# A change to a kernel

A Trainium2 kernel in raw Bass. Each change is traced through the code before it is run; then its result is given, and at the end why.

## The inputs

From the reference program:

~~~python
D_MODEL = 1024
BATCH = 1
SEQ = 256
DEPTH = 2
MIX_WIDTH = D_MODEL
MLA_HEADS = 8
MLA_V = (MIX_WIDTH // 2) // MLA_HEADS
MLA_NOPE = 64
MLA_ROPE = 32
MLA_Q_LORA = D_MODEL // 4
MLA_KV_LORA = D_MODEL // 8
FOX_HEADS = 8
FOX_HEAD_DIM = (MIX_WIDTH // 2) // FOX_HEADS
FOX_W = FOX_HEADS * FOX_HEAD_DIM
IN_SPLITS = (MLA_Q_LORA, MLA_KV_LORA, MLA_ROPE, FOX_W, FOX_W, FOX_W, FOX_HEADS)
IN_COLS = sum(IN_SPLITS)
Q_BLOCK = 128
ROPE_THETA = 10000.0
D_FF = D_MODEL * 7 // 2
N_EXPERTS = 8
TOP_K = 2
EPS = 1e-6
DEPTH_2 = 1
HEAD_DIM = 64
RWKV_HEADS = 8
RWKV_DIM = RWKV_HEADS * HEAD_DIM
LORA_W = 64
LORA_A = 64
LORA_G = 128
RWKV_COLS = 3 * RWKV_DIM + LORA_W + LORA_A + LORA_G
ATTN_PATTERNS = ((128, 1), (512, 4), (2048, 16))
ATTN_HEADS_PER_GROUP = 4
ATTN_HEADS = ATTN_HEADS_PER_GROUP * len(ATTN_PATTERNS)
ATTN_DIM = ATTN_HEADS * HEAD_DIM
ATTN_COLS = 3 * ATTN_DIM
ATTN_OUT_DIM = ATTN_HEADS_PER_GROUP * HEAD_DIM
ROT_DIM = HEAD_DIM // 4
ROPE_THETA_2 = 500000.0
def setup_inputs(seed=0):
    out = dict(first_inputs(seed))
    for name, value in second_inputs(seed + 1).items():
        if name != "x":
            out[name + "_2"] = value
    return out
def setup_inputs(seed=0):
    import zlib
    import numpy as np
    out = dict(_drawn_inputs(seed))
    spreads = {}
    factors = {'q_norm_g': 3.171,
     'norm1_g_2': 2.999,
     'a_gate0_2': 2.722,
     'gn_w_2': 25.458,
     'gn_b_2': 22.396,
     'q_norm_g_2': 6.99,
     'k_norm_g_2': 8.0,
     'b_merge_2': 6.474,
     'b_router_group_2': 33.715,
     'b_router_expert_2': 38.968,
     'norm2_g_2': 7.449}
    for name, (base, spread) in spreads.items():
        noise = np.random.default_rng([zlib.crc32(name.encode()), seed]).standard_normal(out[name].shape)
        drawn = base * np.exp(spread * noise) if base else spread * noise
        out[name] = jnp.asarray(drawn.astype(out[name].dtype))
    for name, factor in factors.items():
        out[name] = (out[name] * factor).astype(out[name].dtype)
    return out
~~~

## The kernel

This version passes the check below. Parts that the changes do not touch are left out, as marked.

~~~python
import itertools
from contextlib import ExitStack, nullcontext
import numpy as np
import concourse.bass as bass
from concourse import mybir
ALU = mybir.AluOpType
ACT = mybir.ActivationFunctionType
F32 = mybir.dt.float32
I32 = mybir.dt.int32
AX = mybir.AxisListType.X
P = 128
D = 1024
DT = D // P
T = 256
TT = T // P
SLOT = 2048
RING, LATE, EXTRA = 14, 2, 4
HEADS = 8
HD = 64
# ... lines 20 to 22 left out
C = 64
# ... lines 24 to 31 left out
    at, out = 0, {}
# ... lines 33 to 39 left out
    at, out = 0, {}
# ... lines 41 to 53 left out
VEC, NVEC = vector_columns()
TAB, NTAB = table_columns()
class Counter:
    def __init__(self, sem):
        self.sem, self.base, self.count = sem, 0, 0
    def up(self, k=1):
        self.count += k
        return self.sem, k
    def at(self, n):
        return self.sem, n + self.base
    def last(self):
        return self.sem, self.base + self.count
# ... lines 66 to 72 left out
class Ring:
    def __init__(self, slots, arrived, used, stream):
        self.slots, self.arrived, self.used, self.stream = slots, arrived, used, stream
        self.landed = [0] * len(slots)
        self.owner = [None] * len(slots)
        self.ordered, self.skipped = 0, 0
class Loads:
    def __init__(self, ring, n, slots=RING, turns=1, order=None):
        assert turns == 1 or n % slots == 0
        self.ring, self.n, self.slots, self.turns = ring, n, slots, turns
        self.first, self.skipped = ring.ordered, ring.skipped
        self.landed, self.owner = list(ring.landed), list(ring.owner)
        self.order = order or list(range(slots))
        for j in range(n * turns):
            p = self.order[j % slots]
            ring.owner[p] = self.first + j
            ring.landed[p] += 1
        ring.ordered += n * turns
    def load(self, sp, j, turn=0):
        p = self.order[j % self.slots]
        at = turn * self.n + (self.first + j)
        if not isinstance(turn, int) or j >= self.slots:
            sp.wait_ge(self.ring.used, at - (self.slots - 1))
        elif self.owner[p] is not None:
            sp.wait_ge(self.ring.used, self.owner[p] + 1)
        sp.dma_start(self.ring.slots[p], self.ring.stream[at + self.skipped]).then_inc(self.ring.arrived[p], 16)
    def head(self, sp):
        for j in range(min(self.slots, self.n)):
            self.load(sp, j)
    def rest(self, sp):
        for j in range(self.slots, self.n):
            self.load(sp, j)
    def ready(self, pe, j, turn=0):
        p = self.order[j % self.slots]
        per = self.n // self.slots if self.turns > 1 else 0
        pe.wait_ge(self.ring.arrived[p], turn * (16 * per) + 16 * (self.landed[p] + j // self.slots + 1))
        return self.ring.slots[p]
    def done(self, j, turn=0):
        return self.ring.used, turn * self.n + (self.first + j + 1)
class Pieces:
    def __init__(self, room, starts, arrived, used, source, widths, follows=None, turned=0):
        self.room, self.starts, self.arrived, self.used, self.source = room, starts, arrived, used, source
        self.widths, self.n, self.follows, self.turned = widths, len(widths), follows, turned
        self.ends = list(itertools.accumulate(widths))
        self.per = self.n // len(arrived)
        assert self.n % len(arrived) == 0
    def place(self, j):
        at = self.starts[j % len(self.starts)]
# ... lines 121 to 129 left out
    def load(self, sp, j, turn=0):
        need = (self.turned + turn) * self.n + self.freed(j)
        if not isinstance(turn, int) or need > 0:
            sp.wait_ge(self.used, need)
        first = self.ends[j] - self.widths[j]
        sp.dma_start(self.place(j), self.source[turn, first * P:self.ends[j] * P].rearrange(
            "(p n) -> p n", p=P)).then_inc(self.arrived[j % len(self.arrived)], 16)
    def head(self, sp):
        for j in range(RING):
            sp.wait_ge(*self.follows.done(j))
            self.load(sp, j)
    def ready(self, eng, j, turn=0):
        at = (self.turned + turn) * (16 * self.per) + 16 * (j // len(self.arrived) + 1)
        eng.wait_ge(self.arrived[j % len(self.arrived)], at)
        return self.place(j)
    def done(self, j, turn=0):
        return self.used, (self.turned + turn) * self.n + (j + 1)
SHARED = {"turned_ready": "flip_out",
          "logits_done": "chain_done", "logits_out": "mid_out",
          "final_ready": "chain_done", "final_used": "mid_out", "rounds_over": "exp_done",
          "squares_added": "row_done", "o_squared": "rot_done", "fin_arrived": "ada_arrived", "y_final": "xg_ready",
          "lat_ready": "hidden_ready", "lat_root": "kk_step", "mixed_ready": "hidden_ready", "lora_done": "chain_done", "lora_out": "mid_out", "inputs_ready": "max_ready",
          "g_done": "z_done", "g_out": "z_out", "keys_ready": "kk_step", "key_squares": "state_out",
          "key_sums": "state_done", "key_roots": "inv_out", "prepared": "forget_step", "bonus_ready": "row_out",
          "bonus_sums": "mask_done", "bonus_out": "mask_out", "rot_out": "turn_out", "outer_ready": "act_step",
# ... lines 155 to 161 stand in the diff
        self.nc, self.dram = nc, dram
        self.counters, self.family = {}, ""
        self.ctx = ctx
        sb = self.persistent
        self.ring = sb("ring", [P, RING, SLOT])
        self.weights = self.new_ring("slot", [self.ring[:, p, :] for p in range(RING)] + [None] * LATE)
        self.used = self.weights.used
        self.xT = sb("x_chan", [P, DT, T])
        self.hT = sb("h_chan", [P, DT, T])
        self.vec = sb("vec_sb", [P, NVEC])
        self.tab = sb("tab_sb", [P, NTAB])
        self.mod = sb("mod", [P, 2, 48])
        self.amp = sb("amp", [P, 2, 2, DT])
        self.rstd = sb("rstd", [P, 4, T])
        self.bank = [ctx.enter_context(nc.psum_tensor(f"bank{i}", [P, 512], F32)) for i in range(8)]
        self.posi = sb("posi", [P, T], I32)
        self.router = {"router1": sb("router1_w", [P, DT, 8])[:, :, :]}
        self.router_b = self.mod[:, 0, 0:36]
    def persistent(self, name, shape, dt=F32):
        return self.ctx.enter_context(self.nc.sbuf_tensor(name, shape, dt))
    def open_late(self, ctx):
        room = ctx.enter_context(self.nc.sbuf_tensor("late", [P, (LATE + EXTRA) * SLOT + 6 * T], F32))
# ... lines 184 to 194 left out
    def new_ring(self, name, slots):
        arrived = [self.ctx.enter_context(self.nc.semaphore(f"{name}_arrived{i}")) for i in range(len(slots))]
        used = self.ctx.enter_context(self.nc.semaphore(f"{name}s_used"))
        return Ring(slots, arrived, used, self.dram["stream"])
    def counter(self, name):
        name = self.family + SHARED.get(name, name)
        if name not in self.counters:
            self.counters[name] = Counter(self.ctx.enter_context(self.nc.semaphore(name)))
        return self.counters[name]
# ... lines 204 to 206 left out
    def v(self, name, i=None):
        s = VEC[name]
        if i is None:
            return self.vec[:, s]
        return self.vec[:, s.start + i:s.start + i + 1]
# ... lines 212 to 218 left out
    def link(ins):
        ins.then_inc(*sig.up())
        eng.wait_ge(*sig.last())
    return link
def keep_warm(k, bank, n):
# ... lines 224 to 234 stand in the diff
                link(mul)
            else:
                mul.then_inc(loads.ring.used, 1)
                dve.wait_ge(*loads.done(j))
ADA_FIRST, ADA_LATE = 8, 12
def dve_bias(k, l, span, link):
    bias = k.vec[:, VEC[f"ada_b{l}"].start + span.start:VEC[f"ada_b{l}"].start + span.stop]
    link(k.nc.vector.tensor_tensor(k.mod[:, l, span], k.mod[:, l, span], bias, ALU.add))
def dve_amp(k, l, n, link):
# ... lines 244 to 275 stand in the diff
            act.wait_ge(*norm.square_used.at(DT))
            norm.act_root(act)
        @block.tensor
        def _(pe):
# ... lines 280 to 295 stand in the diff
        self.k, self.square, self.groups, self.bank = k, square, groups, bank
        self.sq_ready, self.sum_ready = k.counter("squares_ready"), k.counter("sums_ready")
        self.var_ready, self.root_ready = k.counter("var_ready"), k.counter("root_ready")
    def act_squares(self, act):
        at = 0
# ... lines 301 to 304 left out
        k, at = self.k, 0
# ... lines 306 to 312 left out
    def dve_var(self, dve, eps=EPS):
        k = self.k
        for g, (_, _, width) in enumerate(self.groups):
# ... lines 316 to 319 left out
            k.nc.vector.reciprocal(k.rstd[:, g, :], k.rstd[:, g, :]).then_inc(*self.var_ready.up())
# ... lines 321 to 325 left out
class StreamNorm:
    def __init__(self, k, bank):
        self.k, self.bank = k, bank
        self.square_ready, self.square_used = k.counter("square_ready"), k.counter("square_used")
        self.root_ready, self.scaled = k.counter("root_ready"), k.counter("scaled")
        self.squares_added = k.counter("squares_added")
    def act_square(self, act, i, src, scale=1.0):
# ... lines 333 to 340 left out
    def act_own_square(self, act, i, src):
        if i >= 2:
            act.wait_ge(*self.squares_added.at(max(1, i - 2)))
        self.k.nc.scalar.activation(self.k.rstd[:, 1 + i % 2, :], src, ACT.Square).then_inc(*self.square_ready.up())
    def dve_add(self, dve, i):
# ... lines 346 to 348 left out
        rstd = self.k.rstd
        self.k.nc.vector.tensor_tensor(rstd[:, 3, :], rstd[:, 1 + i % 2, :], rstd[:, 1 if i == 1 else 3, :], ALU.add)\
            .then_inc(*self.squares_added.up())
    def pe_sum_last(self, pe):
        ones, rstd = self.k.t("ones"), self.k.rstd
# ... lines 354 to 358 left out
    def act_root(self, act, width=D):
        self.k.nc.scalar.activation(self.k.rstd[:, 0, :], self.bank[:, 0:T], ACT.Sqrt, scale=1.0 / width,
                                    bias=self.k.t("eps")).then_inc(*self.root_ready.up())
# ... lines 362 to 364 left out
    def dve_scale(self, dst, amp, signal):
        for t in range(DT):
            self.k.nc.vector.scalar_tensor_tensor(dst[:, t, :], self.k.xT[:, t, :], amp[:, t:t + 1],
                                                  self.k.rstd[:, 0, :], ALU.mult, ALU.mult).then_inc(*signal.up())
    def act_shift(self, act, dst, shift):
        for t in range(DT):
            act.wait_ge(*self.scaled.at(t + 1))
            self.k.nc.scalar.activation(dst[:, t, :], dst[:, t, :], ACT.Identity, bias=shift[:, t:t + 1])\
                .then_inc(*self.k.counter("h_ready").up())
class TokenNorm(StreamNorm):
    def pe_sums(self, pe):
        rstd, last = self.k.rstd, 1 + (DT - 1) % 2
# ... lines 377 to 386 left out
    def act_token_root(self, inverse):
        self.k.nc.scalar.activation(inverse, self.bank[:, 0:TT], ACT.Sqrt, scale=1.0 / D, bias=self.k.t("eps"))\
            .then_inc(*self.root_ready.up())
    def pe_router(self, pe, weights, bank, tiles, ready):
        R = weights.shape[2]
        for t in tiles:
            pe.wait_ge(*ready.at(t + 1))
            self.k.nc.tensor.matmul(bank[0:R, 0:T], weights[:, t, :], self.k.xT[:, t, :], start=(t == 0),
                                    stop=(t == DT - 1))
# ... lines 396 to 402 stand in the diff
    tile_done, tile_out = S("tile_done"), S("tile_out")
    with ExitStack() as ctx:
        def sb(name, shape, dt=F32):
            return ctx.enter_context(nc.sbuf_tensor(f"{name}{l}", shape, dt))
# ... lines 407 to 415 left out
        oT = k.hT
        sq = score[:, 0, 0:3 * T].rearrange("p (t n) -> p t n", t=3)
        ada_c, ada_product = score[:, 0, D:2 * D], pT[:, 1, :, :].rearrange("p h n -> p (h n)")
        scratch = score[:, 1, :].rearrange("p (t n) -> p t n", t=DT)
# ... lines 420 to 425 stand in the diff
        ends = [n + 1 == len(items) or items[n + 1][1] != items[n][1] for n in range(len(items))]
        def item_done(n):
            return loads.done(items[n][1]) if ends[n] else tile_done.at(n + 1 - sum(ends[:n]))
# ... lines 429 to 431 left out
        with nc.Block() as block:
            @block.sync
            def _(sp):
# ... lines 435 to 443 stand in the diff
                sp.dma_start(qf[64:65, :, :], scratch[0:8, 6, :]).then_inc(*forget_moved.up(16))
                sp.dma_start(kf[96:97, :, :], scratch[0:8, 7, :]).then_inc(*forget_moved.up(16))
                if side is not None:
                    for j in range(2 * side.slots, side.n):
                        side.load(sp, j)
                    for j in range(10, loads.n):
                        sp.wait_ge(*side.done(side.n - side.slots + j - 10))
# ... lines 451 to 459 left out
                nc.gpsimd.memset(kf[64:65, :, :], 1.0).then_inc(*S("pool_step").up())
            @block.tensor
            def _(pe):
# ... lines 463 to 469 stand in the diff
                        w = slot_tiles(w)
                        for t in range(DT):
                            if n == 0:
                                pe.wait_ge(*S("h_ready").at(t + 1))
                            if j < 8:
                                mm = nc.tensor.matmul(b[:, 0:T], w[:, t, i * P:(i + 1) * P], k.hT[:, t, :],
# ... lines 476 to 489 left out
                    mm.then_inc(*((k.used, 1) if ends[n] else tile_done.up()))
                def latent_sums():
                    for g, tiles in enumerate(((0, 1), (2,))):
                        pe.wait_ge(*lat_squares.at(tiles[-1] + 1))
                        for t in tiles:
# ... lines 495 to 521 stand in the diff
                        a(km[0:64, i, :], b[0:64, 0:T], ACT.Copy).then_inc(*tile_out.up())
                    elif kind == "value":
                        a(vm[:, i, :], b[:, :], ACT.Copy).then_inc(*tile_out.up())
                    elif j < 2:
# ... lines 526 to 529 left out
                    elif j < 8:
                        dst, h0, scale = (qf, 2, HD ** -0.5) if j < 4 else (kf, 6, 1.0)
                        h = 2 * (2 * (j - h0) + i)
                        a(dst[0:64, h, :], b[0:64, 0:T], ACT.Copy, scale=scale)
                        a(dst[0:64, h + 1, :], b[64:128, 0:T], ACT.Copy, scale=scale).then_inc(*tile_out.up())
# ... lines 535 to 541 left out
                    if n == 5:
                        act.wait_ge(*lat_var.at(1))
                        a(k.rstd[:, 0:2, :], k.rstd[:, 0:2, :], ACT.Sqrt).then_inc(*lat_root.up())
                    if n == 7:
                        act.wait_ge(*forget_step.at(1))
                        a(e, e, ACT.Exp, scale=-1.0).then_inc(*act_step.up())
                        act.wait_ge(*act_step.last())
                        a(e, e, ACT.Ln, bias=1.0).then_inc(*forget_step.up())
            @block.vector
            def _(dve):
                v = nc.vector
                link = linker(dve, dve_step)
                def modulation(*js):
                    if side is not None:
                        if js[0] == 0:
                            dve.wait_ge(*act_step.at(1))
# ... lines 558 to 564 stand in the diff
                modulation(0, 1)
                dve.wait_ge(*tile_out.at(4))
                link(v.tensor_scalar(z, misc[0:8, :], k.v(f"forget_b{l}")[0:8, :], None, ALU.add))
                link(v.tensor_scalar(lo, z, 0.0, None, ALU.min))
# ... lines 569 to 573 left out
                v.reciprocal(k.rstd[:, 0:2, :], k.rstd[:, 0:2, :]).then_inc(*lat_var.up())
# ... lines 575 to 631 left out
                    mm.then_inc(*(S("tile_done").up() if n % 2 == 0 else (k.used, 1)))
# ... lines 633 to 656 left out
                    dve.wait_ge(*(S("tile_done").at(n // 2 + 1) if n % 2 == 0 else loads.done(10 + n // 2)))
# ... lines 658 to 679 left out
def causal_attention(k, kinds, prob, pT, sums, gains, sq, oT):
    nc = k.nc
    S = k.counter
    units = [(kind, qb, h0) for qb in reversed(range(TT)) for kind in range(2) for h0 in (0, 4)]
    N = len(units)
    scores_done, max_ready, exp_done = S("tile_done"), S("max_ready"), S("exp_done")
# ... lines 686 to 692 left out
    with nc.Block() as block:
        @block.tensor
        def _(pe):
            def scores(u):
                kind, qb, h0 = units[u]
# ... lines 698 to 717 left out
            def values(u):
                kind, qb, h0 = units[u]
# ... lines 720 to 743 left out
        def _(act):
            def exponents(u):
# ... lines 746 to 748 left out
                for i in range(4):
                    if i % 2 == 0:
                        act.wait_ge(*max_ready.at(2 * u + i // 2 + 1))
                    last = nc.scalar.activation(probs[u % 2][:, i, 0:P * (qb + 1)],
                                                pairs[u % 2][i // 2][:, i % 2, 0:P * (qb + 1)], ACT.Exp,
                                                bias=sums[:, u % 2, i:i + 1], accum_out=sums[:, u % 2, 8 + i:9 + i])
# ... lines 755 to 764 left out
            def squares(u):
                kind, qb, h0 = units[u]
# ... lines 767 to 781 left out
        def _(dve):
# ... lines 783 to 799 left out
            def values_out(u):
                kind, qb, h0 = units[u]
# ... lines 802 to 818 left out
def stage_dense(k, l, loads, nxt, norm, nxt_norm):
    nc = k.nc
    S = k.counter
    pairs = chunk_order(FFN_CHUNKS)
    where = {key: j for j, key in enumerate(pairs)}
    silu_done, hidden_ready, hidden_used = S("silu_done"), S("hidden_ready"), S("hidden_used")
    with ExitStack() as ctx:
        def sb(name, shape):
            return ctx.enter_context(nc.sbuf_tensor(name, shape, F32))
        silu = sb("dense_silu", [P, 2, 2, T])
        hidden = sb("dense_hidden", [P, 2, 2, T])
        c_row, product = sb("ada_c", [P, D]), sb("ada_product", [P, D])
# ... lines 831 to 835 left out
        side = Loads(side_ring, own + 24, 3)
        with nc.Block() as block:
            @block.sync
            def _(sp):
# ... lines 840 to 845 left out
                for j in range(loads.slots, loads.n):
                    loads.load(sp, j)
                    done = j - loads.slots + 1
# ... lines 849 to 889 left out
                                mm.then_inc(*S("tile_done").up())
# ... lines 891 to 930 left out
                    dve.wait_ge(*(S("tile_done").at(t // 2 + 1) if t < DT - 2 else loads.done(len(pairs) - 1)))
# ... lines 932 to 937 left out
def stage_route(k, m, norm_gain, shift, norm, loads=None):
    nc = k.nc
    S = k.counter
    E, W, R = m.experts, m.width, m.router_cols
    dve_step, pe_step, act_step = S("dve_step"), S("pe_step"), S("act_step")
    small = m.small
# ... lines 944 to 946 left out
    first = slice(0, max(1, P // W))
# ... lines 948 to 1017 left out
                link(v.tensor_reduce(col("at"), idx, AX, ALU.min))
                link(v.tensor_tensor(hot, iota[:, :, 0:n], col("at").broadcast_to([P, TT, n]), ALU.is_equal))
# ... lines 1020 to 1043 left out
                v.tensor_scalar(col("at"), col("m1"), 0.0, None, ALU.mult).then_inc(*S("logit_step").up())
# ... lines 1045 to 1055 left out
    v, small = k.nc.vector, m.small
    iota, idx, at = spread(k.t("iota")[:, 0:n], TT), small["idx"][:, :, 0:n], small["at"][:, :, :]
# ... lines 1058 to 1066 left out
    def __init__(self, k, m, norm):
        S = k.counter
        self.k, self.m, self.norm = k, m, norm
        self.logits_out, self.logits_turned, self.inverse_ready = S("logits_out"), S("logits_turned"), S("inverse_ready")
        self.tok_turned, self.tok_ready = S("tok_turned"), S("tok_ready")
        self.logit_step, self.exp_done, self.chosen_ready = S("logit_step"), S("exp_done"), S("chosen_ready")
        self.counts_done, self.totals_done, self.fullest_ready = S("counts_done"), S("totals_done"), S("fullest_ready")
        self.turn_banks = [k.bank[i] for i in (2, 3, 6, 7)]
        self.rows = k.rstd[0:m.router_cols, 1, :]
        self.logits = k.bank[1][:, T:T + TT * m.router_cols]
# ... lines 1077 to 1116 left out
        E, R, G, bias = m.experts, m.router_cols, 4, self.k.router_b
# ... lines 1118 to 1142 left out
        v.tensor_scalar(col["at"], col["m1"], 0.0, None, ALU.mult).then_inc(*self.logit_step.up())
# ... lines 1144 to 1156 left out
    small = m.small
# ... lines 1158 to 1171 left out
        last = k.nc.vector.tensor_tensor(own, spread(k.t("iota")[:, 1:W + 1], n), spread_last(m.place[:, t, experts], W),
                                         ALU.is_equal)
# ... lines 1174 to 1230 left out
    def __init__(self, k, m, loads, looped):
        S = k.counter
        self.k, self.m, self.loads, self.looped = k, m, loads, looped
        self.picked, self.xg_ready = S("picked"), S("xg_ready")
        self.silu_done, self.hidden_ready = S("silu_done"), S("hidden_ready")
        self.turned_ready = S("turned_ready")
        self.rows_arrived = None if looped else S("rows_arrived")
        self.y_ready, self.spread_done, self.acc_done = S("y_ready"), S("spread_done"), S("acc_done")
        bank = k.bank
        self.gate_bank, self.up_bank = bank[0:3], bank[3:6]
        self.sum_bank = (bank[6][:, 0:T], bank[6][:, T:2 * T], bank[7][:, 0:T])
        self.gather_bank, self.spread_bank = (bank[3], bank[4]), (bank[5], bank[4])
        self.gate_banks = bank[6:8]
        self.span = (WIDE, NARROW)
        self.tiles = (WIDE // TILE, NARROW // TILE)
        self.blocks = m.width // TILE
# ... lines 1247 to 1267 left out
    def pe_project(self, pe, g, first, banks, width, depth=range(DT)):
# ... lines 1269 to 1434 left out
    def dve_expert(self, dve, g, last, between=None):
# ... lines 1436 to 1456 left out
    v, small, W, E = k.nc.vector, m.small, m.width, m.experts
    at, over, n = small["l"][:, :, :], small["l2"][:, :, :], small["idx"][:, :, :]
# ... lines 1459 to 1470 left out
    S = k.counter
# ... lines 1472 to 1475 left out
    first = more[0]
# ... lines 1477 to 1484 left out
    turns = TT * (m.experts * W // m.block // 4)
# ... lines 1486 to 1653 left out
class LaneWork:
    def __init__(self, k, m, loads, looped):
        S = k.counter
        self.looped = looped
        self.k, self.m, self.loads = k, m, loads
        self.lanes, self.depth, self.per_proj, self.per_half = lane_plan(m.width)
        self.up_end = 2 * self.per_proj
        self.picked, self.xg_ready, self.picks_ready = S("picked"), S("xg_ready"), S("picks_ready")
        self.silu_done, self.hidden_ready = S("silu_done"), S("hidden_ready")
        self.flip_done, self.flip_out = S("flip_done"), S("flip_out")
        self.mask_ready, self.turn_done, self.turn_out = S("mask_ready"), S("turn_done"), S("turn_out")
        self.y_ready, self.spread_done, self.acc_done = S("y_ready"), S("spread_done"), S("acc_done")
        bank = k.bank
        self.gate_bank, self.up_bank, self.flip_bank = bank[2], bank[3], bank[2]
        self.gather_bank, self.spread_bank, self.turn_bank = (bank[5], bank[6]), (bank[4], bank[7]), bank[4]
        self.per_group = self.up_end + 2 * self.per_half
    def at(self, j, g):
        return (j, g) if self.looped else (g * self.per_group + j, 0)
# ... lines 1672 to 1709 left out
    def pe_group(self, pe, g, last=False):
        k, m, loads, W = self.k, self.m, self.loads, self.m.width
# ... lines 1712 to 1765 left out
    def dve_take(self, dve, g, half):
        dve.wait_ge(*self.picked.at(g * 2 + (half + 1)))
        tiles = slice(4 * half, 4 * half + 4)
# ... lines 1769 to 1772 left out
    def dve_group(self, dve, g, last=False):
# ... lines 1774 to 1792 left out
    def dve_collect(self, dve, g, quarters):
        xT = self.k.xT
# ... lines 1795 to 1799 left out
def stage_lanes(k, m, loads, again, family, out, route):
    nc = k.nc
    S = k.counter
    W = m.width
    main = LaneWork(k, m, loads, False)
    G = m.experts // main.lanes
    k.family = family
    more = [LaneWork(k, m, part, True) for part in again]
    first = more[0]
# ... lines 1809 to 1907 left out
class Mixture:
    def __init__(self, k, ctx, name, experts, width, router_name, router_cols, grouped, h_tok=None):
# ... lines 1910 to 1913 left out
        def sb(n, shape, dt=F32):
            return ctx.enter_context(k.nc.sbuf_tensor(f"{name}_{n}", shape, dt))
        E = experts
# ... lines 1917 to 1921 left out
        self.small = {n: sb(n, [P, TT, E]) for n in ("l", "l2", "hot1", "hot2", "idx")}
# ... lines 1923 to 1946 left out
def stage_wide_mixture(k, m, gain, shift, loads, nxt, residual_gate, norm, nxt_norm):
    nc = k.nc
    stage_route(k, m, gain, shift, norm)
    def head(sp):
        for j in range(nxt.slots):
            sp.wait_ge(*loads.done(32 + j, m.experts - 1))
            nxt.load(sp, j)
    family = m.name + "_more_"
    ring = k.new_ring(family + "slot", [k.ring[:, p, :] for p in range(RING - 2, RING)])
# ... lines 1956 to 1959 left out
def stage_mixture(k, m, gain, loads, norm, out):
    m.gain = gain
    family = m.name + "_more_"
    ring = k.new_ring(family + "slot", [k.ring[:, p, :] for p in range(3)])
    again = []
    for r in range(1, -(-T // m.width)):
        ring.skipped = loads.first + loads.skipped - ring.ordered
# ... lines 1967 to 1972 stand in the diff
    return slice(half * HD, half * HD + HD)
def stage_hybrid(k, loads, nxt, nxt_norm):
    nc = k.nc
    with ExitStack() as ctx:
        def sb(name, shape, dt=F32):
            return ctx.enter_context(nc.sbuf_tensor(f"hyb_{name}", shape, dt))
# ... lines 1979 to 2001 left out
def hybrid_front(k, loads, rec, gate, qk, v_tok, dilated, tab2, trig):
    nc = k.nc
    S = k.counter
    mixed, g, v_back = rec.mixed, rec.g, rec.v_back
    r, kx, v_ = mixed[:, 0:4, :], mixed[:, 4:8, :], mixed[:, 8:12, :]
    at, bt, rt, kt = rec.at, rec.bt, rec.rt, rec.kt
# ... lines 2008 to 2014 left out
    angle, turns = k.ring[:, 8, 0:T], k.ring[:, 8, T:2 * T]
# ... lines 2016 to 2020 left out
    banks = k.bank[1:5]
    NB = len(banks)
# ... lines 2023 to 2025 left out
    tile_done, tile_out, mixed_ready = S("tile_done"), S("tile_out"), S("mixed_ready")
# ... lines 2027 to 2032 left out
    scaled, rot_done, rot_out = S("scaled"), S("rot_done"), S("rot_out")
    def done(n):
        return tile_done.at(n // 2 + 1) if n % 2 == 0 else loads.done(n // 2)
# ... lines 2036 to 2041 left out
    with nc.Block() as block:
# ... lines 2043 to 2190 left out
        def _(dve):
# ... lines 2192 to 2202 left out
            v.scalar_tensor_tensor(inner, second_sum, 1.0 / D, inner, ALU.mult, ALU.add).then_inc(*S("var_ready").up())
# ... lines 2204 to 2211 left out
            v.tensor_scalar(own_share, own_share, -1.0, 1.0, ALU.mult, ALU.add).then_inc(*S("var_ready").up())
# ... lines 2213 to 2250 left out
            for t in range(4):
                last = v.scalar_tensor_tensor(tmp[:, t, :], tmp[:, t, :], k.v("r_k", t), r[:, t, :], ALU.mult,
                                              ALU.mult)
            last.then_inc(*bonus_ready.up())
            v.tensor_copy(v_back[:, :, :], v_[:, :, ::-1]).then_inc(*S("dve_step").up())
# ... lines 2256 to 2289 left out
    S = k.counter
# ... lines 2291 to 2295 left out
    scores_done, scores_out, max_ready = S("tile_done"), S("tile_out"), S("max_ready")
# ... lines 2297 to 2409 left out
    S = k.counter
# ... lines 2411 to 2419 left out
    tile_done, tile_out, merge_done, merge_out = S("tile_done"), S("tile_out"), S("rot_done"), S("gate_out")
# ... lines 2421 to 2545 left out
                v.tensor_tensor(acc[:, n, :], acc[:, n, :], gate[:, n, :], ALU.add).then_inc(*S("h_ready").up())
# ... lines 2547 to 2553 left out
class Recurrence:
    def __init__(self, k, mixed, g, tab2, flat, whole, v_back):
        self.k, self.mixed, self.g, self.tab2, self.flat = k, mixed, g, tab2, flat
        self.whole, self.v_back = whole, v_back
        self.at, self.bt, self.rt, self.kt = (k.ring[:, 8 + i, :].rearrange("p (n t) -> p n t", n=8)
                                              for i in range(4))
        self.y, self.bonus, self.v = mixed[:, 0:4, :], mixed[:, 4:8, :], mixed[:, 8:12, :]
        self.decay_end = k.rstd[:, 0, 0:32].rearrange("p (n c) -> p n c", n=8)
    def scan(self, loads):
        k = self.k
        nc = k.nc
        S = k.counter
# ... lines 2566 to 2576 left out
        at, bt, rt, kt = self.at, self.bt, self.rt, self.kt
        banks = [b[:, :].rearrange("p (n t) -> p n t", n=8) for b in k.bank]
# ... lines 2579 to 2585 left out
        chain_done, mid_out, inv_out = S("chain_done"), S("mid_out"), S("inv_out")
        row_done, row_out = S("row_done"), S("row_out")
        mask_done, mask_out = S("mask_done"), S("mask_out")
        z_done, z_out = S("z_done"), S("z_out")
# ... lines 2590 to 2608 left out
        def product(bank, a, b, first=True, last=True):
# ... lines 2610 to 2640 left out
        with nc.Block() as block:
            @block.tensor
            def _(pe):
                def fill(p, i):
                    s, kind = i % 2, i // 2
# ... lines 2646 to 2762 left out
            def _(dve):
# ... lines 2764 to 2766 left out
                def fill(p, i):
                    kind = i // 2
# ... lines 2769 to 2771 left out
                def tail_state(c):
# ... lines 2773 to 2780 left out
                    first, second = slice(c * C, (c + 1) * C), slice(T - (c + 1) * C, T - c * C)
# ... lines 2782 to 2784 left out
                for p in range(2):
                    for s in range(2):
# ... lines 2787 to 2789 left out
                        v.tensor_tensor(inv_t[s], inv_t[s], unit, ALU.add).then_inc(*inv_out.up())
                    for s in range(2):
                        dve.wait_ge(*chain_done.at(chain(p, 0, 1, s)))
                        link(v.tensor_tensor(inv[2 * p + s], b_bank[s], masked(0), ALU.mult))
                        v.tensor_tensor(inv[2 * p + s], inv[2 * p + s], unit, ALU.add).then_inc(*inv_out.up())
                    for i in fills(p, 0):
                        fill(p, i)
                    for level in range(1, LEVELS):
                        closing = closes(p, level - 1)
                        if level < LEVELS - 1:
                            for s in range(2):
                                dve.wait_ge(*chain_done.at(chain(p, level, 0, s)))
                                v.tensor_tensor(low[s], whole[s], masked(7 + level), ALU.mult).then_inc(*inv_out.up())
                        if closing == 0:
                            tail_state(0)
                        for s in range(2):
                            dve.wait_ge(*chain_done.at(chain(p, level, 1, s)))
                            v.tensor_tensor(inv[2 * p + s], inv[2 * p + s], b_bank[s], ALU.add).then_inc(*inv_out.up())
                            if level < LEVELS - 1:
                                dve.wait_ge(*chain_done.at(chain(p, level, 2, s)))
                                v.tensor_tensor(inv_t[s], inv_t[s], c_bank[s], ALU.add).then_inc(*inv_out.up())
# ... lines 2811 to 2822 left out
def program(nc, dram, out):
    with ExitStack() as ctx:
# ... lines 2825 to 2827 left out
        late = k.new_ring("late_slot", [k.ring[:, p, :] for p in range(10, RING)])
        late.skipped = ADA_FIRST
        late_ada = Loads(late, ADA_LATE, RING - 10)
        k.weights.slots += [None] * EXTRA
        k.weights.arrived += late.arrived
        k.weights.landed += late.landed
        k.weights.owner += [None] * EXTRA
# ... lines 2835 to 2841 stand in the diff
                k.weights.skipped += n * turns
        names = list(loads)
        wide_arrived = [ctx.enter_context(nc.semaphore(f"wide_arrived{i}")) for i in range(23)]
        widths = block_widths()
        starts = [(end - width) % (RING * SLOT) for end, width in zip(itertools.accumulate(widths), widths)]
        wide = Pieces(k.ring[:, :, :].rearrange("p s n -> p (s n)"), starts, wide_arrived,
                      ctx.enter_context(nc.semaphore("wide_used")), dram["wide"], widths, follows=loads["mix1"])
        def after(name):
            if name == "mix1":
# ... lines 2851 to 2860 stand in the diff
            m = Mixture(k, stage, "moe1", 8, 96, "router1", 8, False)
            stage_wide_mixture(k, m, k.amp[:, 1, 1, :], k.mod[:, 1, 24:32], wide, loads["hybrid"],
                               k.mod[:, 1, 40:48], norms["moe1"], norms["hybrid"])
        with ExitStack() as scope:
            k.open_late(scope)
            stage_hybrid(k, loads["hybrid"], loads["moe2"], norms["moe2"])
# ... lines 2867 to 2879 left out
def ffn_slots(gate, up, down, chunks_per_group):
    E, _, F = gate.shape
# ... lines 2882 to 2887 left out
def lane_slots(gate, up, down, width):
    E, _, F = gate.shape
# ... lines 2890 to 2900 left out
def block_pieces(gate, up, down):
    E = gate.shape[0]
# ... lines 2903 to 2956 left out
def kernel(**inputs):
# ... lines 2958 to 2960 left out
    vec = np.zeros((P, NVEC), np.float32)
# ... lines 2962 to 2974 left out
    for name, key in (("qn_g", "q_norm_g_2"), ("kn_g", "k_norm_g_2")):
        put(name, np.tile(x[key].reshape(-1), 2))
    parts = []
# ... lines 2978 to 2984 stand in the diff
        cq, ckv, kr, fq, fk, fv, fl = np.split(w, cut[:-1], axis=1)
        misc = np.zeros((D, P), w.dtype)
        misc[:, 0:8] = fl
        misc[:, 64:96] = kr
        misc[:, 96:112], misc[:, 112:128] = kr[:, 16:32], kr[:, 0:16]
        head = slots_of(np.concatenate([cq, ckv, misc, fq, fk, fv], axis=1))
        add(head[0:4])
# ... lines 2992 to 3013 left out
    dram = {n: nc.dram_tensor(n, a.shape, mybir.dt.from_np(a.dtype), kind="ExternalInput").ap()
            for n, a in arrays.items()}
    dram["rows"] = nc.dram_tensor("rows", (MOE_ROWS + T, D), F32, kind="Internal").ap()
# ... lines 3017 to 3042 left out
~~~

## The check

Each version is built for the chip and then run in the instruction-level simulator with its race detector on. The run must end, and the outputs must be finite and agree with the reference within bounds. A version can fail by a data race, a semaphore race, a deadlock, NaN or inf, wrong values, a read of memory that it has not written, or a refusal by the build. The simulator fills memory that was never written with NaN and refuses most reads of bytes that still belong to an earlier tile.

## Change 1, to the kernel above

~~~diff
--- before.py
+++ after.py
@@ -155,7 +155,7 @@
           "lora_arrived": "ada_arrived", "tab2_arrived": "x_arrived", "router_arrived": "ada_arrived",
           "logits_turned": "rot_done", "inverse_ready": "kk_step", "tok_turned": "z_done", "tok_ready": "z_out",
           "counts_done": "state_done", "totals_done": "y_done", "zeroed": "forget_moved", "rows_placed": "forget_step",
-          "rows_arrived": "x_arrived", "sums_stored": "ada_arrived", "rows_mixed": "kk_step", "rows_turned": "z_done",
+          "rows_arrived": "x_arrived", "amp_ready": "kk_step", "sums_stored": "ada_arrived", "rows_mixed": "kk_step", "rows_turned": "z_done",
           "rows_added": "z_out"}
 class Core:
     def __init__(self, nc, ctx, dram):
@@ -224,11 +224,11 @@
     ident = k.t("ident")
     for _ in range(n):
         k.nc.tensor.matmul(bank[:, 0:P], ident, ident, start=True, stop=True)
-def dve_modulation(k, dve, loads, slots, l, c_row, product, link, first=0):
+def dve_modulation(k, dve, loads, slots, l, c_row, product, link, first=0, column=None):
     for j in slots:
         w = loads.ready(dve, j)
         for i in range(2):
-            at = 2 * (first + j) + i
+            at = 2 * (first + j) + i if column is None else column(j, i)
             mul = k.nc.vector.tensor_tensor_reduce(product, w[:, i * D:(i + 1) * D], c_row, 1.0, 0.0, ALU.mult,
                                                    ALU.add, accum_out=k.mod[:, l, at:at + 1])
             if i == 0:
@@ -244,32 +244,56 @@
     g = (f"attn_g{l}", f"ffn_g{l}")[n]
     link(k.nc.vector.scalar_tensor_tensor(k.amp[:, l, n, :], k.mod[:, l, 24 * n + 8:24 * n + 16], 1.0, k.v(g),
                                           ALU.add, ALU.mult))
-def stage_setup(k, loads, nxt, side):
+class FirstModulation:
+    EARLY, TILES = 2, 6
+    def __init__(self, k, loads):
+        self.k, self.loads = k, loads
+        self.c_row, self.product = k.ring[:, RING - 1, 0:D], k.ring[:, RING - 1, D:2 * D]
+    def dve(self, dve, slots, link):
+        dve_modulation(self.k, dve, self.loads, slots, 0, self.c_row, self.product, link,
+                       column=lambda t, i: DT * i + t)
+    def dve_tile(self, dve, t, link):
+        k = self.k
+        k.nc.vector.tensor_tensor(k.hT[:, t, :], k.xT[:, t, :], k.rstd[:, 0, :], ALU.mult)\
+            .then_inc(*k.counter("scaled").up())
+        if t >= self.EARLY:
+            self.dve(dve, [t], link)
+    def act_tile(self, act, t):
+        k, a = self.k, self.k.nc.scalar.activation
+        ready = k.counter("amp_ready")
+        shift, scale, amp = k.mod[:, 0, t:t + 1], k.mod[:, 0, DT + t:DT + t + 1], k.amp[:, 0, 0, t:t + 1]
+        bias = VEC["ada_b0"].start
+        act.wait_ge(*self.loads.done(t))
+        a(shift, shift, ACT.Identity, bias=k.vec[:, bias + t:bias + t + 1]).then_inc(*ready.up())
+        a(scale, scale, ACT.Identity, scale=k.v("attn_g0", t), bias=amp).then_inc(*ready.up())
+        act.wait_ge(*ready.last())
+        act.wait_ge(*k.counter("scaled").at(t + 1))
+        a(k.hT[:, t, :], k.hT[:, t, :], ACT.Identity, scale=scale, bias=shift).then_inc(*k.counter("h_ready").up())
+def stage_setup(k, mod, nxt):
     nc = k.nc
+    loads = mod.loads
     small = k.counter("small_arrived")
     act_step = k.counter("act_step")
     x_arrived = k.counter("x_arrived")
-    c_row, product = (k.hT[:, i:i + 4, :].rearrange("p t n -> p (t n)") for i in (0, 4))
     norm = StreamNorm(k, k.bank[0])
     with nc.Block() as block:
         @block.sync
         def _(sp):
-            sp.dma_start(c_row, k.dram["c_row"].partition_broadcast(P)).then_inc(*small.up(16))
+            sp.dma_start(mod.c_row, k.dram["c_row"].partition_broadcast(P)).then_inc(*small.up(16))
             sp.dma_start(k.vec[:, :], k.dram["vec"][:, :]).then_inc(*small.up(16))
-            for j in range(4):
+            sp.dma_start(k.xT[:, :, :], k.dram["xT"][:, :, :]).then_inc(*x_arrived.up(16))
+            sp.dma_start(k.tab[:, :], k.dram["tab"][:, :]).then_inc(*x_arrived.up(16))
+            for j in range(mod.EARLY):
                 loads.load(sp, j)
-            sp.dma_start(k.tab[:, :], k.dram["tab"][:, :]).then_inc(*x_arrived.up(16))
-            sp.dma_start(k.xT[:, :, :], k.dram["xT"][:, :, :]).then_inc(*x_arrived.up(16))
-            for j in range(4, loads.n):
+            for j in range(mod.TILES // 2):
+                nxt.load(sp, j)
+            for j in range(mod.EARLY, loads.n):
                 loads.load(sp, j)
             sp.dma_start(k.router["router1"], k.dram["router1"][:, :, :]).then_inc(*k.counter("router_arrived").up(16))
-            nxt.load(sp, 0)
-            nxt.load(sp, 1)
-            side.head(sp)
         @block.scalar
         def _(act):
             act.wait_ge(*small.at(32))
-            nc.scalar.activation(c_row, c_row, ACT.Silu).then_inc(*act_step.up())
+            nc.scalar.activation(mod.c_row, mod.c_row, ACT.Silu).then_inc(*act_step.up())
             act.wait_ge(*x_arrived.at(32))
             for t in range(DT):
                 norm.act_square(act, t, k.xT[:, t, :])
@@ -280,16 +304,16 @@
             pe.wait_ge(*x_arrived.at(32))
             for t in range(DT):
                 norm.pe_sum(pe, t, norm.bank, t == 0, t == DT - 1)
-            keep_warm(k, k.bank[7], 32)
+            keep_warm(k, k.bank[7], 16)
         @block.vector
         def _(dve):
             link = linker(dve, k.counter("dve_step"))
+            dve.wait_ge(*small.at(32))
+            scale = k.vec[:, VEC["ada_b0"].start + DT:VEC["ada_b0"].start + 2 * DT]
+            link(k.nc.vector.scalar_tensor_tensor(k.amp[:, 0, 0, :], scale, 1.0, k.v("attn_g0"), ALU.add, ALU.mult))
             dve.wait_ge(*act_step.at(1))
-            dve_modulation(k, dve, loads, range(6), 0, c_row, product, link)
+            mod.dve(dve, range(mod.EARLY), link)
             norm.dve_inverse(dve, link)
-            dve_modulation(k, dve, loads, range(6, ADA_FIRST), 0, c_row, product, link)
-            dve_bias(k, 0, slice(0, 2 * ADA_FIRST), link)
-            dve_amp(k, 0, 0, link)
     k.close()
 class Norms:
     def __init__(self, k, square, groups, bank, lead="ones", count=None):
@@ -396,7 +420,7 @@
 def slot_tiles(w):
     return w.rearrange("p (t m) -> p t m", t=DT)
 UQ, UKV = 4, 5
-def stage_mixer(k, l, loads, nxt, norm, nxt_norm, side=None):
+def stage_mixer(k, l, loads, nxt, norm, nxt_norm, side=None, mod=None):
     nc = k.nc
     S = k.counter
     dve_step, act_step = S("dve_step"), S("act_step")
@@ -420,6 +444,9 @@
         z, lo, e, F, negF = (scratch[0:8, i, :] for i in (3, 4, 5, 6, 7))
         banks, lat_sums = k.bank[1:6], k.bank[0]
         NB = len(banks)
+        joint = mod.TILES if mod is not None else 0
+        def bank_of(n):
+            return k.bank[6] if n == joint - 1 else banks[n % NB]
         items = [("tile", j, m) for j in range(4) for m in range(2)]
         items += [("query", UQ, h) for h in range(HEADS)] + [("key", UKV, h) for h in range(HEADS)]
         items += [("value", UKV, t) for t in range(TT)] + [("tile", j, m) for j in range(6, 10) for m in range(2)]
@@ -435,9 +462,13 @@
                 sp.dma_start(k.posi[:, :], k.dram["pos1"].partition_broadcast(P)).then_inc(*S("small_arrived").up(16))
                 if side is not None:
                     sp.dma_start(ada_c, k.dram["c_row"].partition_broadcast(P)).then_inc(*S("ada_arrived").up(16))
-                    for j in range(2, 10):
+                    for j in range(mod.TILES // 2, 6):
                         loads.load(sp, j)
-                    for j in range(side.slots, 2 * side.slots):
+                    for j in range(side.slots - 1):
+                        side.load(sp, j)
+                    for j in range(6, 10):
+                        loads.load(sp, j)
+                    for j in range(side.slots - 1, 2 * side.slots):
                         side.load(sp, j)
                 sp.wait_ge(*S("pool_step").at(2))
                 sp.wait_ge(*forget_step.at(4))
@@ -463,7 +494,7 @@
                 def product(n):
                     kind, j, i = items[n]
                     w = loads.ready(pe, j)
-                    b = banks[n % NB]
+                    b = bank_of(n)
                     if n >= NB:
                         pe.wait_ge(*tile_out.at(n - NB + 1))
                     if kind == "tile":
@@ -495,27 +526,43 @@
                             mm = nc.tensor.matmul(lat_sums[:, g * T:(g + 1) * T], k.t("ones"), sq[:, t, :],
                                                   start=(t == tiles[0]), stop=(t == tiles[-1]))
                     mm.then_inc(*lat_sum.up())
+                def joint_products():
+                    for t in range(DT):
+                        pe.wait_ge(*S("h_ready").at(t + 1))
+                        for n in range(joint):
+                            kind, j, i = items[n]
+                            w = slot_tiles(loads.ready(pe, j))
+                            mm = nc.tensor.matmul(bank_of(n)[:, 0:T], w[:, t, i * P:(i + 1) * P], k.hT[:, t, :],
+                                                  start=(t == 0), stop=(t == DT - 1))
+                            if t == DT - 1:
+                                mm.then_inc(*((k.used, 1) if ends[n] else tile_done.up()))
                 keep_warm(k, k.bank[7], 10 if l else 5)
-                for n in range(len(items)):
+                if joint:
+                    joint_products()
+                    latent_sums()
+                for n in range(joint, len(items)):
                     if n == 8:
                         pe.wait_ge(*lat_ready.at(2))
                     if n == 16:
                         pe.wait_ge(*lat_ready.at(3))
                     product(n)
-                    if n == 4:
+                    if n == 4 and not joint:
                         latent_sums()
             @block.scalar
             def _(act):
                 a = nc.scalar.activation
                 if l:
                     norm.act_root(act)
-                norm.act_shift(act, k.hT, k.mod[:, l, 0:8])
+                    norm.act_shift(act, k.hT, k.mod[:, l, 0:8])
+                else:
+                    for t in range(DT):
+                        mod.act_tile(act, t)
                 if side is not None:
                     act.wait_ge(*S("ada_arrived").at(16))
                     a(ada_c, ada_c, ACT.Silu).then_inc(*act_step.up())
                 for n, (kind, j, i) in enumerate(items):
                     act.wait_ge(*item_done(n))
-                    b = banks[n % NB]
+                    b = bank_of(n)
                     if kind == "query":
                         a(qm[:, i, :], b[:, 0:T], ACT.Copy, scale=96 ** -0.5).then_inc(*tile_out.up())
                     elif kind == "key":
@@ -558,7 +605,10 @@
                         dve_modulation(k, dve, side, js, l, ada_c, ada_product, link, ADA_FIRST)
                 if l:
                     norm.dve_inverse(dve, link)
-                norm.dve_scale(k.hT, k.amp[:, l, 0, :], norm.scaled)
+                    norm.dve_scale(k.hT, k.amp[:, l, 0, :], norm.scaled)
+                else:
+                    for t in range(DT):
+                        mod.dve_tile(dve, t, link)
                 dve.wait_ge(*S("small_arrived").at(16))
                 dve_angles(k, link, cos, sin, scratch[:, 0, :], scratch[:, 1, :], k.t("freq1"))
                 v.tensor_copy(scratch[:, 2, :], cos[:, :]).then_inc(*S("angle_ready").up())
@@ -1967,6 +2017,7 @@
         again.append(Loads(ring, 24, 3, 8))
     stage_lanes(k, m, loads, again, family, out, TokenRoute(k, m, norm))
 HYBRID_RING = 5
+FIRST_ORDER = [8, 9, 0, 1, 2, 3, 4, 5, 6, 7, 10, 11, 12, 13]
 LAST_ORDER = [5, 6, 8, 9, 10, 11, 12, 13, RING, RING + 1, 7, 1, RING + 2, RING + 3, RING + 4, 2, 3, 4, 0, RING + 5]
 ATTN_OUT, RWKV_OUT, MERGE_OUT = 24, 25, 27
 def head_slice(half):
@@ -2835,7 +2886,7 @@
         loads = {}
         for name, n, ring, turns in plan:
             if RUN is None or name in RUN:
-                loads[name] = Loads(k.weights, n, ring, turns, LAST_ORDER if name == "moe2" else None)
+                loads[name] = Loads(k.weights, n, ring, turns, {"moe2": LAST_ORDER, "mix0": FIRST_ORDER}.get(name))
                 if name == "ada":
                     k.weights.skipped += 48 - ADA_FIRST
             else:
@@ -2851,10 +2902,11 @@
                 return wide
             at = names.index(name) + 1
             return loads[names[at]] if at < len(names) else Loads(k.weights, 0)
-        stage_setup(k, loads["ada"], after("ada"), late_ada)
+        mod = FirstModulation(k, loads["ada"])
+        stage_setup(k, mod, after("ada"))
         norms = {name: (TokenNorm if name == "moe2" else StreamNorm)(k, k.bank[b]) for name, b in (
             ("mix0", 0), ("dense", 5), ("mix1", 4), ("moe1", 5), ("hybrid", 0), ("moe2", 0))}
-        stage_mixer(k, 0, loads["mix0"], after("mix0"), norms["mix0"], norms["dense"], late_ada)
+        stage_mixer(k, 0, loads["mix0"], after("mix0"), norms["mix0"], norms["dense"], late_ada, mod)
         stage_dense(k, 0, loads["dense"], after("dense"), norms["dense"], norms["mix1"])
         stage_mixer(k, 1, loads["mix1"], after("mix1"), norms["mix1"], norms["moe1"])
         with ExitStack() as stage:
@@ -2978,7 +3030,10 @@
     def add(slots):
         parts.extend((slots, i) for i in range(len(slots)))
     for l in range(2):
-        add(x["ada_w"][l].T.reshape(24, 2, P, D).transpose(0, 2, 1, 3).reshape(24, P, SLOT))
+        tiles = x["ada_w"][l].T.reshape(48, P, D)
+        if l == 0:
+            tiles = tiles[[DT * i + t for t in range(DT) for i in range(2)] + list(range(2 * DT, 48))]
+        add(tiles.reshape(24, 2, P, D).transpose(0, 2, 1, 3).reshape(24, P, SLOT))
     def mixer(l):
         w = x["w_in"][l]
         cut = np.cumsum([256, 128, 32, 512, 512, 512, 8])
~~~

### Trace

1. The hunks, in order.
 - `SHARED` gains `"amp_ready": "kk_step"`, a semaphore alias.
 - `dve_modulation` gains `column`, which selects the `k.mod` column.
 - `FirstModulation` and `stage_setup`: `c_row` and `product` move from `k.hT` to ring slot 13. Only ada slots 0 and 1 are reduced in setup. `k.amp[:,0,0]` now holds (1+bias)·gain. Three mixer loads are issued early. `side.head`, `dve_bias` and `dve_amp` go.
 - `keep_warm` drops to 16 products.
 - `stage_mixer`: `joint` = 6, `bank_of`, a new SP order, `joint_products`, `act_tile`, `dve_tile`.
 - `FIRST_ORDER` sets the slot order of mix0. `program` builds `mod`.
 - Host packing reorders layer 0's first 16 ada tiles.

2. Host packing against columns. The list gives tiles 0,8,1,9,…,7,15, so slot t holds tiles t and 8+t. `column=lambda t, i: DT * i + t` gives t for i=0 and 8+t for i=1. At t=0 that is 0 and 8; at t=4, 4 and 12; at t=7, 7 and 15. Tiles 16 to 47 stay in place, so the late slots are unaffected.

3. Arithmetic. `amp` is (bias_scale+1)·g. `a(scale, scale, ACT.Identity, scale=k.v("attn_g0", t), bias=amp)` gives g·s + g(1+b). The last activation gives x·rstd·that + shift, with shift already biased. The Trainium skill's ScalarE page allows per-partition scale and bias pointers, so the operands are legal and the value is the former one.

4. Setup ordering. `dve.wait_ge(*small.at(32))` covers both `c_row` and `vec` before `amp` is written. `act_step.at(1)` then covers the Silu of `c_row`. x and tab are two DMAs of 16 and their readers wait for 32. `product` is written before anything reads it. `nxt.load` for j=0,1,2 goes to slots 8, 9, 0. Slots 8 and 9 have no owner; slot 0 belongs to ada 0, so SP waits used ≥ 1. Ada loads 0 and 1 are issued before that wait and DVE raises `used` to 2, so it ends.

5. Can slot 13 be overwritten by `side.load(3)` while DVE still uses `c_row`? That load has j < slots and no owner, so it carries no wait of its own. On SP it follows mix0 loads 6 to 9, which go to slots 4, 5, 6, 7 with waits used ≥ 5, 6, 7, 8. The eighth increment is on the i=1 multiply of ada slot 7, the last use of slot 13. PE also raises `used`, but only after `h_ready` 8, which follows `act.wait_ge(*self.loads.done(7))`. So 8 can come only from DVE, and slot 13 is safe. Side loads 0 to 2 touch slots 10 to 12, which nobody else has used.

6. Does SP stall the mixer? Loads 3, 4, 5 wait used ≥ 2, 3, 4. DVE reaches those with ada loads 1 to 3, which setup has issued. The joint products need only loads 0 to 2. The first `modulation(0, 1)` needs side 0 and 1, issued next. No cycle appears.

7. Banks. Items 0 to 4 sit in banks 1 to 5 and item 5 in bank 6. Item 6 takes `banks[1]` = bank 2 after `tile_out.at(2)`, so item 1 has left. Item 9 takes bank 5 after 5. Item 10 takes bank 1 after 6, later than item 0 needs. Each joint group has its own bank and one `start`, so the interleaved accumulation does not clear another group's bits. Tile 7 raises, by item: tile_done 1, used 9, tile_done 2, used 10, tile_done 3, used 11, which agrees with `item_done`. PE's `latent_sums` needs only ACT's evacuation of items 0 to 2, which does not depend on item 6.

8. The activations of `act_tile`. The shift and scale results are written in place, then `act.wait_ge(*ready.last())` waits for 2, 4, …, 16, relative to the base. `scaled.at(t + 1)` orders DVE's write of `hT`. `loads.done(t)` orders both `mod` columns: the i=0 multiply is waited by `link` before i=1 increments `used`. The chain closes.

9. Who else uses `kk_step` in this stage? The printed map has `"lat_root": "kk_step"`, and `counter` builds the name from `self.family + SHARED.get(name, name)`. The family at construction is "", and no change of it is printed before the layer-0 mixer. So `amp_ready` and `lat_root` are one `Counter`.

10. The counts on it. In layer 0, `act_tile` runs eight times with two `ready.up()` each, so kk_step rises by 16 before ACT starts its item loop. At n == 5 ACT executes `act.wait_ge(*lat_var.at(1))` and then `a(k.rstd[:, 0:2, :], k.rstd[:, 0:2, :], ACT.Sqrt).then_inc(*lat_root.up())`, which is increment 17. Before the change it was increment 1 of the stage.

11. The consumer. `v.reciprocal(k.rstd[:, 0:2, :], k.rstd[:, 0:2, :])` on DVE reads and rewrites what the Sqrt writes, and must wait for `lat_root`. The wait itself is in lines 569 to 573, which are left out. No hunk touches that region, so it is unchanged. Neighbouring cross-engine waits name fixed counts: `lat_var.at(1)`, `lat_ready.at(2)`, `tile_out.at(4)`. `last()` appears on an engine waiting for its own step. A wait `lat_root.at(1)` is then met by `act_tile(0)`'s first activation. Only a `last()`, traced after the ACT block, would ask for 17.

12. Does another edge order the two? DVE raises `lat_var` to 1, ACT starts the Sqrt after it, and DVE goes on to the reciprocal. `tile_out.at(4)` is earlier than the Sqrt. With the wait already met, no printed signal goes from Sqrt to reciprocal. DVE then touches `rstd[:, 0:2]` while ACT reads and writes it. All increments of kk_step here come from ACT in sequence, so the fault shows as unordered memory accesses, not as competing incrementers.

13. Layer 1. `act_tile` is not called there, `joint` is 0, and `lat_root` is increment 1 as before. The fault belongs to layer 0 only.

14. Weighing. Slot 13, the slot order, the banks and the algebra hold. The alias of `amp_ready` onto the semaphore that `lat_root` uses in the same stage does not, unless the unseen wait asks for the last count. The forecast is a data race on `k.rstd[:, 0:2, :]` between ACT's Sqrt and DVE's reciprocal in the first mixer.

Verdict before the run: it fails with a data race (chance of passing: 20 in 100).

### Result

The version failed with a data race.

~~~text
RaceCondition: Single-core race (core 0)
READ(rstd) without proper synchronization with prior op WRITE(rstd) which is DVE instruction #68, but this READ is only synchronized with DVE instructions through #67.
Prior Instruction I-723 : DVE Reciprocal wait:S[dve_step]>=27 out=[dt.float32@rstd_set:[[1024, 128], [1, 512]]] in=[dt.float32@rstd_set:[[1024, 128], [1, 512]]]  update:S[var_ready]++1
Current Instruction I-725 : DVE TensorScalarPtr wait:S[kk_step]>=1 out=[dt.float32@pT0_set:[[2048, 128], [1, 256]]] in=[dt.float32@pT0_set:[[2048, 128], [1, 256]], dt.float32@vec_sb_set+64:[[258, 128], [1, 1]], dt.float32@rstd_set:[[1024, 128], [1, 256]]] op0=AluOpType.mult reverse0=False op1=AluOpType.mult reverse1=False apply_transpose=False is_tensor_scalar_addr=False is_scalar_tensor_tensor=True is_tensor_tensor_scan=False negate_second_output=False  update:S[hidden_ready]++1
~~~

## Trying a fix

Steps 9 to 12 found the alias. The message corrects step 11's consumer: DVE's `TensorScalarPtr` I-725 waits `kk_step`>=1, already met by `amp_ready`, so ACT's Sqrt no longer orders it behind Reciprocal I-723. `amp_ready` needs a counter idle here; `silu_done`, used by `stage_dense`, likely is.

~~~diff
--- before.py
+++ after.py
@@ -156,5 +156,5 @@
           "logits_turned": "rot_done", "inverse_ready": "kk_step", "tok_turned": "z_done", "tok_ready": "z_out",
           "counts_done": "state_done", "totals_done": "y_done", "zeroed": "forget_moved", "rows_placed": "forget_step",
-          "rows_arrived": "x_arrived", "amp_ready": "kk_step", "sums_stored": "ada_arrived", "rows_mixed": "kk_step", "rows_turned": "z_done",
+          "rows_arrived": "x_arrived", "amp_ready": "silu_done", "sums_stored": "ada_arrived", "rows_mixed": "kk_step", "rows_turned": "z_done",
           "rows_added": "z_out"}
 class Core:
~~~

With `amp_ready` on `silu_done`, the first `kk_step` increment in the layer-0 mixer is the Sqrt's again, so I-725 waits for it and hence for I-723. No semaphore is added, since `stage_dense` already creates this one. The 16 increments likely pass into its base when the stage closes, as those on `kk_step` did. The remaining risk is a left-out use of `silu_done` in the mixer, or a later fault that this race hid. Chance of passing: 80 in 100.

The patched version passed the check.

The run confirms that giving `amp_ready` another counter clears the race; it was not run on a chip. The patch cures the fault: I-725's wait on `kk_step` means the Sqrt again. It adds no wait and keeps every other part of the change. Two guesses rested on left-out lines: that the mixer leaves `silu_done` idle, and that its 16 increments pass into the base at the close. The pass agrees with both but shows neither separately. The words "as those on `kk_step` did" have no support either: the failed run ended in this mixer, and the body of `k.close()` is left out.

## Why change 1 failed

The rule, from the code: a fixed-count wait proves its producer only if no other increment can reach that count first. Before the change only `lat_root`, of the printed users, raised `kk_step` in this mixer, so a count of 1 implied both earlier writes of `rstd`, the reciprocal's and the Sqrt's. A chip could be harmed: the Trainium skill's VectorE page says the DRAIN does not make a same-engine read-after-write safe, and ACT's Sqrt may still be unfinished when `rstd` is read.

The trace in hindsight. The verdict, a data race in the first mixer, was right. Steps 9 and 10 decided it: the alias, and 16 increments before the Sqrt's 17th.

Step 11 is false where it says that the reciprocal "must wait for `lat_root`". The mixer's printed line ends `.then_inc(*lat_var.up())`, and ACT waits for `lat_var` before the Sqrt, so the reciprocal precedes the Sqrt. The waiter is the later scaling, so placing the wait "in lines 569 to 573", before the reciprocal, is false too.

Step 12 is false: "DVE raises `lat_var` to 1, ACT starts the Sqrt after it, and DVE goes on to the reciprocal". The reciprocal itself raises `lat_var`, so that pair is ordered. Step 14 repeats the wrong pair, "ACT's Sqrt and DVE's reciprocal".

The message settles step 11's doubt: the wait is for 1. Step 7 on `latent_sums` rested partly on left-out lines.

To carry over. When a change aliases a new counter onto an existing semaphore, list every user of that semaphore in the same stage and check whether the new increments, here 16 ahead of the Sqrt, already meet an older fixed-count wait. Read each quoted line's `then_inc` to its end before naming who waits.
